# A change to a kernel

A Trainium2 kernel in raw Bass. Each change is traced through the code before it is run; then its result is given, and at the end why.

## The inputs

From the reference program:

~~~python
D_MODEL = 1024
BATCH = 1
SEQ = 1024
DEPTH = 1
CHUNK = 64
BLOCK = 128
N_META = 16
FRONT = BLOCK
META_START = FRONT - N_META
N_MIXERS = 3
SB_DIM = 128
SB_HEADS = D_MODEL // SB_DIM
DIFF_DIM = 128
DIFF_HEADS = D_MODEL // (2 * DIFF_DIM)
SWA_DIM = 64
SWA_Q_HEADS = D_MODEL // SWA_DIM
SWA_KV_HEADS = SWA_Q_HEADS // 8
SWA_GROUP = SWA_Q_HEADS // SWA_KV_HEADS
WINDOW = 128
WINDOW_CHUNKS = WINDOW // CHUNK
D_FF = 2816
ROPE_THETA = 10000.0
RMS_EPS = 1e-5
NEG = -1e30
HI = lax.Precision.HIGHEST
kernel_name = "hybrid_stickbreak_diff_swa_macaron"
_drawn_inputs = setup_inputs
def setup_inputs(seed: int = 0) -> dict:
    key = jax.random.key(seed)
    ks = jax.random.split(key, 19)
    n_sb = len(range(0, DEPTH, N_MIXERS))
    n_diff = len(range(1, DEPTH, N_MIXERS))
    n_swa = len(range(2, DEPTH, N_MIXERS))
    def normal(k, shape, scale):
        return scale * jax.random.normal(k, shape, jnp.float32)
    def gain(k, shape):
        return 1.0 + 0.02 * jax.random.normal(k, shape, jnp.float32)
    swa_cols = (SWA_Q_HEADS + 2 * SWA_KV_HEADS) * SWA_DIM
    return {
        "x": normal(ks[0], (BATCH, SEQ, D_MODEL), 1.0),
        "meta_tokens": normal(ks[1], (N_META, D_MODEL), 1.0),
        "ffn1_norm": gain(ks[2], (DEPTH, D_MODEL)),
        "ffn1_w_in": normal(ks[3], (DEPTH, D_MODEL, 2 * D_FF), D_MODEL ** -0.5),
        "ffn1_w_out": normal(ks[4], (DEPTH, D_FF, D_MODEL), D_FF ** -0.5),
        "mix_norm": gain(ks[5], (DEPTH, D_MODEL)),
        "ffn2_norm": gain(ks[6], (DEPTH, D_MODEL)),
        "ffn2_w_in": normal(ks[7], (DEPTH, D_MODEL, 2 * D_FF), D_MODEL ** -0.5),
        "ffn2_w_out": normal(ks[8], (DEPTH, D_FF, D_MODEL), D_FF ** -0.5),
        "sb_w_qkv": normal(ks[9], (n_sb, D_MODEL, 3 * SB_HEADS * SB_DIM), D_MODEL ** -0.5),
        "sb_w_o": normal(ks[10], (n_sb, SB_HEADS * SB_DIM, D_MODEL), D_MODEL ** -0.5),
        "diff_w_qkv": normal(ks[11], (n_diff, D_MODEL, 3 * DIFF_HEADS * 2 * DIFF_DIM), D_MODEL ** -0.5),
        "diff_lambda": normal(ks[12], (n_diff, 4, DIFF_DIM), 0.1),
        "diff_subln": gain(ks[13], (n_diff, 2 * DIFF_DIM)),
        "diff_w_o": normal(ks[14], (n_diff, DIFF_HEADS * 2 * DIFF_DIM, D_MODEL), D_MODEL ** -0.5),
        "swa_w_qkv": normal(ks[15], (n_swa, D_MODEL, swa_cols), D_MODEL ** -0.5),
        "swa_sinks": normal(ks[16], (n_swa, SWA_Q_HEADS), 0.5),
        "swa_w_o": normal(ks[17], (n_swa, SWA_Q_HEADS * SWA_DIM, D_MODEL), D_MODEL ** -0.5),
        "final_norm": gain(ks[18], (D_MODEL,)),
    }
def setup_inputs(seed=0):
    import zlib
    import numpy as np
    out = dict(_drawn_inputs(seed))
    spreads = {}
    factors = {'meta_tokens': 3.045,
     'ffn1_norm': 6.193,
     'mix_norm': 4.176,
     'ffn2_norm': 8.0,
     'final_norm': 2.901}
    for name, (base, spread) in spreads.items():
        noise = np.random.default_rng([zlib.crc32(name.encode()), seed]).standard_normal(out[name].shape)
        drawn = base * np.exp(spread * noise) if base else spread * noise
        out[name] = __import__('jax').numpy.asarray(drawn.astype(out[name].dtype))
    for name, factor in factors.items():
        out[name] = (out[name] * factor).astype(out[name].dtype)
    return out
~~~

## The kernel

This version passes the check below. Parts that the changes do not touch are left out, as marked.

~~~python
from contextlib import ExitStack
import concourse.bass as bass
from concourse import mybir
F32 = mybir.dt.float32
F32R = mybir.dt.float32r
ALU = mybir.AluOpType
ACT = mybir.ActivationFunctionType
P = 128
BANK = 512
FRAMES, META, D_MODEL = 1024, 16, 1024
TOKENS = FRAMES + META
KT = D_MODEL // P
D_FF = 2816
FF_PAIRS = D_FF // (2 * P)
HEADS = 8
EPS = 1e-5
Q_SCALE = float(P) ** -0.5
NEG = -1e30
# ... lines 19 to 24 stand in the diff
        q_begin, q_end = chunk * BANK, (chunk + 1) * BANK
        for tile in range(q_end // P - 1, -1, -1):
            first = min(max(tile * P, q_begin), q_end - 2 * P)
            mask = None if tile * P < q_begin else P - (tile * P - first)
            steps.append((chunk, tile, first, q_end - first, mask))
        steps.append((chunk, META_TILE, q_begin, BANK, None))
    return steps
STEPS = attention_steps()
# ... lines 33 to 51 stand in the diff
    if isinstance(value, int) and value <= 0:
        return
    engine.wait_ge(semaphore, value)
def build(nc, x, meta, gains_in, w1_in, w1_out, w2_in, w2_out, w_qkv, w_o, g_final, out):
    ctx = ExitStack()
    with ctx:
        def sbuf(name, shape, dtype):
            return ctx.enter_context(nc.sbuf_tensor(name, shape, dtype))
        def sem(name):
            return ctx.enter_context(nc.semaphore(name))
        h = sbuf("h", [P, KT, TOKENS], F32)
        u_hi = sbuf("u_hi", [P, KT, TOKENS], F32R)
        u_lo = sbuf("u_lo", [P, KT, TOKENS], F32R)
        scratch = sbuf("scratch", [P, 8192], F32)
# ... lines 66 to 70 left out
        ident = sbuf("ident", [P, P], F32)
        ones = sbuf("ones", [P, P], F32)
        gains = sbuf("gains", [P, 3, KT], F32)
        stats = sbuf("stats", [P, KT, 4], F32)
        eps = sbuf("eps", [P, 1], F32)
        psum = ctx.enter_context(nc.psum_tensor("psum", [P, 8, BANK], F32))
        def piece(arena, at, *dims):
            size = 1
            for n in dims:
                size *= n
            flat = arena[:, at:at + size]
            if len(dims) == 2:
                return flat.rearrange("p (a b) -> p a b", a=dims[0])
# ... lines 84 to 90 stand in the diff
        stage_g = piece(scratch, 0, KT, 2 * P)
        stage_u = piece(scratch, 2048, KT, 2 * P)
        stage_d = piece(scratch, 4096, 2, D_MODEL)
        silu_g = piece(scratch, 6144, 2, BANK)
        hidden = piece(scratch, 7168, 2, BANK)
# ... lines 96 to 99 left out
        v_t = piece(scratch, 6656, TOKENS)
# ... lines 101 to 108 left out
        wq = piece(work, 0, 2, KT, P)
        w_kv = piece(work, 2048, 2, KT, P)
        wo = piece(work, 4096, 2, D_MODEL)
# ... lines 112 to 119 left out
        const_set = sem("const_set")
        gains_loaded = sem("gains_loaded")
        x_loaded = [sem(f"x_loaded{i}") for i in range(4)]
        x_transposed = sem("x_transposed")
        h_low = sem("h_low")
        h_high = sem("h_high")
        norms = [{name: sem(f"norm{n}_{name}") for name in
                  ("squared", "summed", "root", "rstd", "un", "hi", "lo")} for n in range(3)]
        ffns = [{name: sem(f"ffn{n}_{name}") for name in
                 ("g_loaded", "u_loaded", "d_loaded", "g_hi", "u_hi", "d_hi", "g_split", "u_split",
                  "d_split", "gate", "up", "silu", "hidden", "hid_hi", "hid_lo", "down", "added")}
                for n in range(2)]
        a_loaded = [sem(f"a_loaded{i}") for i in range(2)]
        a_hi = sem("a_hi")
# ... lines 134 to 139 stand in the diff
        eps_set = sem("eps_set")
        exped = sem("exped")
        logged = sem("logged")
        softplused = sem("softplused")
        sp_hi_done = sem("sp_hi_done")
        sp_lo_done = sem("sp_lo_done")
        summed = sem("summed")
        completed = sem("completed")
        logw_done = sem("logw_done")
        w_done = sem("w_done")
        w_hi_done = sem("w_hi_done")
        w_lo_done = sem("w_lo_done")
        weighed = sem("weighed")
        o_hi_done = sem("o_hi_done")
        o_lo_done = sem("o_lo_done")
        gain_loaded = sem("gain_loaded")
        out_transposed = sem("out_transposed")
        out_squared = sem("out_squared")
        out_total = sem("out_total")
        out_root = sem("out_root")
        out_rstd = sem("out_rstd")
        out_scaled = sem("out_scaled")
        out_stored = [sem(f"out_stored{i}") for i in range(4)]
# ... lines 163 to 169 stand in the diff
        def norm_over(engine, n):
            engine.wait_ge(norms[n]["lo"], KT * (len(FRAME_CHUNKS) if n == 2 else len(ALL_CHUNKS)))
        block = ctx.enter_context(nc.Block())
        @block.sync
        def _(sp_eng):
            def load_x(t):
                rows = META if t == META_TILE else P
                src = meta[:, :] if t == META_TILE else x[t * P:(t + 1) * P, :]
                if t >= 4:
                    sp_eng.wait_ge(x_transposed, t - 3)
                sp_eng.dma_start(x_tiles[0:rows, t % 4, :], src).then_inc(x_loaded[t % 4], 16)
# ... lines 181 to 186 left out
            def ffn_rest(n):
                s = ffns[n]
                with sp_eng.Fori(1, FF_PAIRS) as i:
                    gate, up, down = ffn_sources(n, i)
                    sp_eng.wait_ge(s["g_split"], i)
                    sp_eng.dma_start(stage_g, gate).then_inc(s["g_loaded"], 16)
                    sp_eng.wait_ge(s["u_split"], i)
# ... lines 194 to 207 stand in the diff
            def load_a(unit, kind, head):
                slot = unit[0] % 2
                if kind == 3:
                    src = w_o[bass.ds(head * P, P), :]
                else:
                    src = w_qkv[:, bass.ds((head + kind * HEADS) * P, P)].rearrange("(k p) f -> p k f", p=P)
                dst = stage_a[:, slot, :]
                if kind != 3:
                    dst = dst.rearrange("p (k f) -> p k f", k=KT)
                wait(sp_eng, a_split, unit[0] - 1 + 4 * unit[1])
                sp_eng.dma_start(dst, src).then_inc(a_loaded[slot], 16)
# ... lines 219 to 244 left out
        def _(pool):
# ... lines 246 to 261 left out
                def split_gate_up(turn):
                    pool.wait_ge(s["g_hi"], turn + 1)
                    nc.gpsimd.tensor_tensor(wg[:, 1], stage_g, wg[:, 0].bitcast(F32), ALU.subtract)\
                        .then_inc(s["g_split"], 1)
                    pool.wait_ge(s["u_hi"], turn + 1)
                    nc.gpsimd.tensor_tensor(wu[:, 1], stage_u, wu[:, 0].bitcast(F32), ALU.subtract)\
                        .then_inc(s["u_split"], 1)
# ... lines 269 to 286 left out
            def head(hd, last):
                for s in range(SLOTS):
                    if s < S:
                        n, rows = STEPS[s][3], META if STEPS[s][1] == META_TILE else P
                        pool.wait_ge(sp_hi_done, S * hd + s + 1)
                        nc.gpsimd.tensor_tensor(sp_lo[0:rows, s % 2, 0:n], sp[0:rows, s % 3, 0:n],
                                                sp_hi[0:rows, s % 2, 0:n].bitcast(F32), ALU.subtract)\
                            .then_inc(sp_lo_done, 1)
                    if 2 <= s < S + 2:
                        t = s - 2
                        n, rows = STEPS[t][3], META if STEPS[t][1] == META_TILE else P
                        pool.wait_ge(w_hi_done, S * hd + t + 1)
                        nc.gpsimd.tensor_tensor(w_lo[0:rows, t % 2, 0:n], wf[0:rows, t % 2, 0:n],
                                                w_hi[0:rows, t % 2, 0:n].bitcast(F32), ALU.subtract)\
# ... lines 301 to 307 stand in the diff
                else:
                    split_weights((5, hd), 3)
                    split_weights((6, hd), 1)
# ... lines 311 to 313 left out
            with pool.Fori(0, HEADS - 1) as hd:
                head(hd, last=False)
            head(HEADS - 1, last=True)
# ... lines 317 to 329 stand in the diff
                    wait(act, s["summed"], m - 2)
                    nc.scalar.activation(sq[:, m % 3, 0:cols], h[:, kt, at:at + cols], ACT.Square)\
                        .then_inc(s["squared"], 1)
                def root(c):
                    cols = chunks[c][1]
                    act.wait_ge(s["summed"], KT * (c + 1))
                    if c >= 2:
                        act.wait_ge(s["un"], KT * (c - 1))
                    nc.scalar.activation(rstd[:, c % 2, 0:cols], psum[:, NORM_BANK + c, 0:cols], ACT.Sqrt,
                                         scale=1.0 / D_MODEL, bias=eps[:, 0:1]).then_inc(s["root"], 1)
                def hi(c, kt):
                    m, (at, cols) = c * KT + kt, chunks[c]
                    act.wait_ge(s["un"], m + 1)
# ... lines 343 to 352 stand in the diff
                    hi(0, kt)
                for c in range(1, len(chunks)):
# ... lines 355 to 360 stand in the diff
                act.wait_ge(s["g_loaded"], 16 * turn + 16)
                nc.scalar.activation(wg[:, 0], stage_g, ACT.Copy).then_inc(s["g_hi"], 1)
                act.wait_ge(s["u_loaded"], 16 * turn + 16)
                nc.scalar.activation(wu[:, 0], stage_u, ACT.Copy).then_inc(s["u_hi"], 1)
            def ffn(n, chunks):
                s = ffns[n]
                per_turn = 2 * len(chunks)
                def turn(i, last):
                    for c, (at, cols) in enumerate(chunks):
                        for ft in range(2):
# ... lines 371 to 377 left out
                            if m == 0:
                                act.wait_ge(s["d_loaded"], 16 * i + 16)
                                nc.scalar.activation(wd[:, 0], stage_d, ACT.Copy).then_inc(s["d_hi"], 1)
                    if not last:
                        split_gate_up(n, i + 1)
# ... lines 383 to 392 stand in the diff
                index = unit[0] + 4 * unit[1]
                src = stage_a[:, unit[0] % 2, :]
                if kind != 3:
                    src = src.rearrange("p (k f) -> p k f", k=KT)
                act.wait_ge(a_loaded[unit[0] % 2], 16 * (unit[0] // 2 + 1) + 32 * unit[1])
                nc.scalar.activation(dst[:, 0], src, ACT.Copy).then_inc(a_hi, 1)
            def head(hd, first, last):
# ... lines 400 to 418 stand in the diff
                        _, tile, _, n, _ = STEPS[s]
                        rows = META if tile == META_TILE else P
                        z, z_sb, e = psum[0:rows, s % 2, 0:n], zs[0:rows, s % 4, 0:n], sp[0:rows, s % 3, 0:n]
                        act.wait_ge(scored, S * hd + s + 1)
                        wait(act, w_done, S * hd + (s - 3 if s >= 4 else 0))
                        nc.scalar.activation(z_sb, z, ACT.Copy).then_inc(z_read, 1)
                        wait(act, sp_lo_done, S * hd + (s - 2 if s >= 3 else 0))
                        nc.scalar.activation(e, z, ACT.Abs).then_inc(z_read, 1)
                        act.wait_ge(z_read, 2 * (S * hd + s + 1))
                        nc.scalar.activation(e, e, ACT.Exp, scale=-1.0).then_inc(exped, 1)
                        act.wait_ge(exped, S * hd + s + 1)
                        nc.scalar.activation(e, e, ACT.Ln, bias=1.0).then_inc(logged, 1)
                    if 2 <= s < S + 2:
                        t = s - 2
                        n, rows = STEPS[t][3], META if STEPS[t][1] == META_TILE else P
                        act.wait_ge(logw_done, S * hd + t + 1)
# ... lines 435 to 468 stand in the diff
                for half in range(2):
                    m = 2 * t + half
                    act.wait_ge(out_transposed, m + 1)
                    wait(act, out_squared, m - 1)
                    nc.scalar.activation(square_out[:, m % 2, :], psum[:, m % 8, :], ACT.Square,
                                         accum_out=stats[:, t, half:half + 1]).then_inc(out_squared, 1)
                act.wait_ge(out_total, t + 1)
                nc.scalar.activation(stats[:, t, 3:4], stats[:, t, 2:3], ACT.Sqrt, scale=1.0 / D_MODEL,
                                     bias=eps[:, 0:1]).then_inc(out_root, 1)
        @block.vector
        def _(dve):
            nc.vector.memset(eps[:], EPS).then_inc(eps_set, 1)
# ... lines 481 to 487 stand in the diff
                def lo(c, kt):
                    m, (at, cols) = c * KT + kt, chunks[c]
                    dve.wait_ge(s["hi"], m + 1)
                    nc.vector.tensor_tensor(u_lo[:, kt, at:at + cols], un[:, m % 3, 0:cols],
                                            u_hi[:, kt, at:at + cols].bitcast(F32), ALU.subtract)\
                        .then_inc(s["lo"], 1)
                for c, (at, cols) in enumerate(chunks):
                    dve.wait_ge(s["root"], c + 1)
                    nc.vector.reciprocal(rstd[:, c % 2, 0:cols], rstd[:, c % 2, 0:cols]).then_inc(s["rstd"], 1)
                    dve.wait_ge(s["rstd"], c + 1)
                    for kt in range(KT):
                        m = c * KT + kt
                        wait(dve, s["lo"], m - 2)
                        nc.vector.scalar_tensor_tensor(out=un[:, m % 3, 0:cols], in0=h[:, kt, at:at + cols],
                                                       scalar=gains[:, n, kt:kt + 1], in1=rstd[:, c % 2, 0:cols],
                                                       op0=ALU.mult, op1=ALU.mult).then_inc(s["un"], 1)
                        if kt:
                            lo(c, kt - 1)
                    lo(c, KT - 1)
                norm_over(dve, n)
            def ffn(n, chunks):
                s = ffns[n]
                per_turn, adds = 2 * len(chunks), KT * len(chunks)
                with dve.Fori(0, FF_PAIRS) as i:
# ... lines 512 to 525 left out
                    for c, (at, cols) in enumerate(chunks):
                        for dt in range(KT):
                            m = c * KT + dt
                            dve.wait_ge(s["down"], adds * i + m + 1)
# ... lines 530 to 559 stand in the diff
                        t = s - 2
                        chunk, tile, at, n, _ = STEPS[t]
                        rows = META if tile == META_TILE else P
                        at -= chunk * BANK
                        dve.wait_ge(summed, S * hd + t + 1)
# ... lines 565 to 567 left out
                    if s < S:
# ... lines 569 to 573 left out
                        dve.wait_ge(softplused, S * hd + s + 1)
                        if s >= 2 and STEPS[s - 2][1] == META_TILE:
                            dve.wait_ge(summed, S * hd + s - 1)
# ... lines 577 to 579 left out
                    if 2 <= s < S + 2:
                        t = s - 2
                        n, rows = STEPS[t][3], META if STEPS[t][1] == META_TILE else P
                        dve.wait_ge(w_done, S * hd + t + 1)
# ... lines 584 to 607 stand in the diff
            dve.wait_ge(h_high, META_TILE + 1)
            norm(0, ALL_CHUNKS)
# ... lines 610 to 621 stand in the diff
            dve.wait_ge(gain_loaded, 16)
            def scale_rows(t):
# ... lines 624 to 641 left out
        def _(pe):
            def product(dst, w_halves, x_halves, start, stop):
                (wh, wl), (xh, xl) = w_halves, x_halves
# ... lines 645 to 665 stand in the diff
                        nc.tensor.matmul(psum[:, NORM_BANK + c, 0:cols], ones[:], sq[:, m % 3, 0:cols],
                                         start=kt == 0, stop=kt == KT - 1).then_inc(s["summed"], 1)
            def ffn(n, chunks):
                s = ffns[n]
                per_turn, adds = 2 * len(chunks), KT * len(chunks)
                with pe.Fori(0, FF_PAIRS) as i:
                    for c, (at, cols) in enumerate(chunks):
                        pe.wait_ge(norms[n * 2]["lo"], KT * (c + 1))
# ... lines 674 to 688 left out
                    for c, (at, cols) in enumerate(chunks):
                        pe.wait_ge(s["hid_lo"], per_turn * i + 2 * c + 2)
                        for dt in range(KT):
# ... lines 692 to 695 left out
                            for ft in range(2):
                                last = product(psum[:, 4 + m % 4, 0:cols], (wd[:, 0, ft, d], wd[:, 1, ft, d]),
# ... lines 698 to 741 stand in the diff
                    keys = slice(tile * P, tile * P + rows)
# ... lines 743 to 749 stand in the diff
                    last = product(dst, (k[:, 0, keys], k[:, 1, keys]), (q[:, 0, at:at + n], q[:, 1, at:at + n]),
                                   start=True, stop=mask_at is None)
                    if mask_at is not None:
                        last = nc.tensor.matmul(psum[:, t % 2, 0:2 * P], ident_r[:], mask[:, mask_at:mask_at + 2 * P],
                                                start=False, stop=True, skip_group_check=True)
                    last.then_inc(scored, 1)
                def running_sum(t, triangle, start, stop):
                    chunk, tile, at, n, _ = STEPS[t]
                    rows = META if tile == META_TILE else P
                    at -= chunk * BANK
                    dst = psum[:, 2 + chunk, at:at + n]
# ... lines 761 to 764 left out
                def weigh(t):
                    chunk, tile, at, n, _ = STEPS[t]
                    rows = META if tile == META_TILE else P
# ... lines 768 to 820 stand in the diff
            for t in range(FRAMES // P):
                if t >= 4:
                    pe.wait_ge(out_scaled, 2 * (t - 3))
                for kt in range(KT):
                    last = nc.tensor.transpose(psum[:, (2 * t + kt // 4) % 8, (kt % 4) * P:(kt % 4 + 1) * P],
                                               h[:, kt, t * P:(t + 1) * P], ident[:])
                    if kt % 4 == 3:
                        last.then_inc(out_transposed, 1)
def kernel(**inputs):
# ... lines 830 to 833 left out
    gains = np.stack([np.asarray(inputs[name][0]).reshape(KT, P).T for name in ("ffn1_norm", "mix_norm", "ffn2_norm")],
# ... lines 835 to 848 left out
~~~

## The check

Each version is built for the chip and then run in the instruction-level simulator with its race detector on. The run must end, and the outputs must be finite and agree with the reference within bounds. A version can fail by a data race, a semaphore race, a deadlock, NaN or inf, wrong values, a read of memory that it has not written, or a refusal by the build. The simulator fills memory that was never written with NaN and refuses most reads of bytes that still belong to an earlier tile. The race detector takes semaphore waits and drains, with what follows from them, as order. Queue order serves between TensorE's matmuls and transposes, except in the row-tile case below; on another engine it does not order a compute instruction's write after an earlier compute instruction's read, whatever the distance. It also counts as data races, when nothing orders them, two engines on one PSUM bank and 32-partition quadrant, reads included; two matmuls from different row tiles of one tiling mode into one bank and quadrant; and two Pool instructions in which different Q7 cores both read or both write the same 16 partitions, the cores being counted from each operand's start partition. A wait on an engine's compute instruction covers its earlier compute instructions. Most reads of SBUF or PSUM bytes last written under another tensor's name are refused, padding included.

## Change 1, to the kernel above

~~~diff
--- before.py
+++ after.py
@@ -19,6 +19,7 @@
 ALL_CHUNKS = [(0, 348), (348, 348), (696, 344)]
 FRAME_CHUNKS = [(0, BANK), (BANK, BANK)]
 META_TILE = FRAMES // P
+X_TILES = [range(0, 3), range(3, 6), range(6, META_TILE + 1)]
 def attention_steps():
     steps = []
     for chunk in (1, 0):
@@ -33,19 +34,21 @@
 S = len(STEPS)
 COMPLETIONS = sum(tile != META_TILE for _, tile, _, _, _ in STEPS)
 LAST_OF_CHUNK = {chunk: max(t for t in range(S) if STEPS[t][0] == chunk) for chunk in (0, 1)}
-SLOTS = S + 3
-G_V, G_Q1, G_K, G_VT, G_Q0, G_O = 0, 3, 4, 7, 10, 11
-GROUPS_FIRST, GROUPS = 11, 27
+SLOTS = S + 4
+G_Q1, G_K, G_VT, G_O = 0, 1, 4, 7
+O_GROUPS, V_GROUPS = 16, 3
+Q0_BANK, O_BANK = 6, 7
 VT_GROUPS = [(0, 4), (4, 8), (8, 9)]
-Q0_SLOTS = 4
-def o_groups(slot, place):
-    if slot < Q0_SLOTS:
-        return []
-    if slot < Q0_SLOTS + 4:
-        return [2 * (slot - Q0_SLOTS) + place]
-    return [8 + slot - 8] if place == 1 and slot < 16 else []
+V_SLOT = S + 1
+OLD_GROUPS = V_GROUPS + G_O + V_GROUPS
+GROUPS = G_O + O_GROUPS + V_GROUPS
+def first_v_group(first):
+    return G_O if first else G_O + O_GROUPS
 def group_base(h):
-    return 0 if isinstance(h, int) and h == 0 else GROUPS * h - (GROUPS - GROUPS_FIRST)
+    return V_GROUPS if isinstance(h, int) and h == 0 else GROUPS * h - (GROUPS - OLD_GROUPS)
+GROUPS_BEFORE_LAST_O = GROUPS * HEADS - (GROUPS - OLD_GROUPS) - V_GROUPS
+def bank_of(g):
+    return 6 + (g + 1) % 2
 def completions_before(t):
     return sum(STEPS[s][1] != META_TILE for s in range(t))
 def wait(engine, semaphore, value):
@@ -84,7 +87,7 @@
             if len(dims) == 3:
                 return flat.rearrange("p (a b c) -> p a b c", a=dims[0], b=dims[1])
             return flat
-        x_tiles = piece(scratch, 4096, 4, D_MODEL)
+        x_tiles = piece(scratch, 0, 4, D_MODEL)
         sq = piece(scratch, 4096, 3, BANK)
         rstd = piece(scratch, 5632, 2, BANK)
         un = piece(scratch, 6656, 3, BANK)
@@ -134,6 +137,8 @@
         a_split = sem("a_split")
         grouped = sem("grouped")
         evacuated = sem("evacuated")
+        q0_grouped = sem("q0_grouped")
+        q0_evacuated = sem("q0_evacuated")
         proj_hi = sem("proj_hi")
         scored = sem("scored")
         z_read = sem("z_read")
@@ -163,7 +168,7 @@
         CONSTANTS = 8
         NORM_BANK = 3
         def attention_over(engine):
-            engine.wait_ge(evacuated, GROUPS_FIRST + GROUPS * (HEADS - 1) + 16)
+            engine.wait_ge(evacuated, GROUPS_BEFORE_LAST_O + O_GROUPS)
         def ffn_over(engine, n):
             chunks = len(ALL_CHUNKS) if n == 0 else len(FRAME_CHUNKS)
             engine.wait_ge(ffns[n]["added"], FF_PAIRS * chunks * KT)
@@ -194,14 +199,14 @@
                     sp_eng.dma_start(stage_u, up).then_inc(s["u_loaded"], 16)
                     sp_eng.wait_ge(s["d_split"], i)
                     sp_eng.dma_start(stage_d, down).then_inc(s["d_loaded"], 16)
-            for t in range(4):
+            load_x(0)
+            sp_eng.dma_start(gains[:], gains_in[:, :, :]).then_inc(gains_loaded, 16)
+            for t in range(1, META_TILE + 1):
                 load_x(t)
             gate, up, down = ffn_sources(0, 0)
+            sp_eng.wait_ge(x_transposed, META_TILE + 1)
             sp_eng.dma_start(stage_g, gate).then_inc(ffns[0]["g_loaded"], 16)
-            for t in range(4, 9):
-                load_x(t)
             sp_eng.dma_start(stage_u, up).then_inc(ffns[0]["u_loaded"], 16)
-            sp_eng.dma_start(gains[:], gains_in[:, :, :]).then_inc(gains_loaded, 16)
             sp_eng.wait_ge(norms[0]["lo"], len(ALL_CHUNKS) * KT)
             sp_eng.dma_start(stage_d, down).then_inc(ffns[0]["d_loaded"], 16)
             ffn_rest(0)
@@ -301,7 +306,7 @@
                             .then_inc(w_lo_done, 1)
                     if s == 5 and not last:
                         split_weights((3, hd), 2)
-                    if s == 7 and not last:
+                    if s == 9 and not last:
                         split_weights((4, hd), 0)
                 if last:
                     split_weights((3, hd), 3)
@@ -317,13 +322,15 @@
             ffn(1)
         @block.scalar
         def _(act):
-            for t in range(9):
-                cols = META if t == META_TILE else P
-                act.wait_ge(x_transposed, t + 1)
-                b = (2 * t + 1) % 8
-                src = psum[:, b, :].rearrange("p (k c) -> p k c", k=4)[:, :, 0:cols]
-                nc.scalar.activation(h[:, 4:8, t * P:t * P + cols], src, ACT.Copy).then_inc(h_high, 1)
-            def norm(n, chunks, meanwhile):
+            def take_high(c):
+                for t in X_TILES[c]:
+                    cols = META if t == META_TILE else P
+                    act.wait_ge(x_transposed, t + 1)
+                    src = psum[:, 6 * (t % 2) + 1, :].rearrange("p (k c) -> p k c", k=4)[:, :, 0:cols]
+                    nc.scalar.activation(h[:, 4:8, t * P:t * P + cols], src, ACT.Copy).then_inc(h_high, 1)
+                act.wait_ge(h_high, X_TILES[c][-1] + 1)
+                act.wait_ge(h_low, X_TILES[c][-1] + 1)
+            def norm(n, chunks, before_chunk, meanwhile):
                 s = norms[n]
                 def square(c, kt):
                     m, (at, cols) = c * KT + kt, chunks[c]
@@ -343,10 +350,12 @@
                     nc.scalar.activation(u_hi[:, kt, at:at + cols], un[:, m % 3, 0:cols], ACT.Copy)\
                         .then_inc(s["hi"], 1)
                 for c in (0, 1):
+                    before_chunk(c)
                     for kt in range(KT):
                         square(c, kt)
-                meanwhile()
                 root(0)
+                if len(chunks) > 2:
+                    before_chunk(2)
                 for kt in range(KT):
                     if len(chunks) > 2:
                         square(2, kt)
@@ -355,6 +364,8 @@
                     root(c)
                     for kt in range(KT):
                         hi(c, kt)
+                    if c == 1:
+                        meanwhile()
                 norm_over(act, n)
             def split_gate_up(n, turn):
                 s = ffns[n]
@@ -383,10 +394,8 @@
                 with act.Fori(0, FF_PAIRS - 1) as i:
                     turn(i, last=False)
                 turn(FF_PAIRS - 1, last=True)
-            act.wait_ge(h_low, 9)
-            act.wait_ge(h_high, 9)
             act.wait_ge(eps_set, 1)
-            norm(0, ALL_CHUNKS, lambda: split_gate_up(0, 0))
+            norm(0, ALL_CHUNKS, take_high, lambda: split_gate_up(0, 0))
             ffn(0, ALL_CHUNKS)
             def split_weights(unit, kind):
                 dst = (wq, w_kv, w_kv, wo)[kind]
@@ -400,19 +409,19 @@
                 base = group_base(hd)
                 def group_ready(g):
                     act.wait_ge(grouped, base + g + 1)
-                group_ready(G_V + 2)
+                act.wait_ge(grouped, base)
                 split_weights((2, 0) if first else (6, hd - 1), 1)
                 group_ready(G_Q1)
-                nc.scalar.activation(q[:, 0, BANK:], psum[:, 6 + G_Q1 % 2, :], ACT.Copy, scale=Q_SCALE)\
+                nc.scalar.activation(q[:, 0, BANK:], psum[:, bank_of(G_Q1), :], ACT.Copy, scale=Q_SCALE)\
                     .then_inc(proj_hi, 1)
                 for c, (at, cols) in enumerate(ALL_CHUNKS):
                     group_ready(G_K + c)
-                    nc.scalar.activation(k[:, 0, at:at + cols], psum[:, 6 + (G_K + c) % 2, 0:cols], ACT.Copy)\
+                    nc.scalar.activation(k[:, 0, at:at + cols], psum[:, bank_of(G_K + c), 0:cols], ACT.Copy)\
                         .then_inc(proj_hi, 1)
                 for c, (t0, t1) in enumerate(VT_GROUPS):
                     rows = META if t0 == META_TILE else P
                     group_ready(G_VT + c)
-                    src = psum[0:rows, 6 + (G_VT + c) % 2, 0:(t1 - t0) * P].rearrange("p (t d) -> p t d", d=P)
+                    src = psum[0:rows, bank_of(G_VT + c), 0:(t1 - t0) * P].rearrange("p (t d) -> p t d", d=P)
                     nc.scalar.activation(v[0:rows, 0, t0:t1, :], src, ACT.Copy).then_inc(proj_hi, 1)
                 for s in range(SLOTS):
                     if s < S:
@@ -435,34 +444,34 @@
                         wait(act, w_lo_done, S * hd + (t - 1 if t >= 2 else 0))
                         nc.scalar.activation(wf[0:rows, t % 2, 0:n], zs[0:rows, t % 4, 0:n], ACT.Exp)\
                             .then_inc(w_done, 1)
-                    if s == Q0_SLOTS - 1:
-                        group_ready(G_Q0)
-                        nc.scalar.activation(q[:, 0, 0:BANK], psum[:, 6 + G_Q0 % 2, :], ACT.Copy, scale=Q_SCALE)\
+                    if s == KT - 1:
+                        act.wait_ge(q0_grouped, hd + 1)
+                        nc.scalar.activation(q[:, 0, 0:BANK], psum[:, Q0_BANK, :], ACT.Copy, scale=Q_SCALE)\
                             .then_inc(proj_hi, 1)
                     if s == 5 and not last:
                         split_weights((3, hd), 2)
-                    if s == 7 and not last:
+                    if s == 9 and not last:
                         split_weights((4, hd), 0)
-                    for chunk, slot in ((1, LAST_OF_CHUNK[1] + 4), (0, SLOTS - 1)):
+                    for chunk, slot in ((1, LAST_OF_CHUNK[1] + 5), (0, SLOTS - 1)):
                         if s == slot:
                             act.wait_ge(weighed, S * hd + LAST_OF_CHUNK[chunk] + 1)
                             nc.scalar.activation(o[:, 0, chunk * BANK:(chunk + 1) * BANK], psum[:, 4 + chunk, :],
                                                  ACT.Copy).then_inc(o_hi_done, 1)
                 if not first:
-                    group_ready(GROUPS - 1)
+                    group_ready(G_O + O_GROUPS - 1)
                 split_weights((3, hd) if last else (5, hd), 3)
             def split_first_weights():
                 split_weights((0, 0), 2)
                 split_weights((1, 0), 0)
             ffn_over(act, 0)
-            norm(1, ALL_CHUNKS, split_first_weights)
+            norm(1, ALL_CHUNKS, lambda c: None, split_first_weights)
             nc.scalar.preload_act_table_set("natural_log_exp_and_others")
             head(0, first=True, last=False)
             with act.Fori(1, HEADS - 1) as hd:
                 head(hd, first=False, last=False)
             head(HEADS - 1, first=False, last=True)
             attention_over(act)
-            norm(2, FRAME_CHUNKS, lambda: split_gate_up(1, 0))
+            norm(2, FRAME_CHUNKS, lambda c: None, lambda: split_gate_up(1, 0))
             ffn(1, FRAME_CHUNKS)
             ffn_over(act, 1)
             for t in range(FRAMES // P):
@@ -481,7 +490,7 @@
             for t in range(META_TILE + 1):
                 cols = META if t == META_TILE else P
                 dve.wait_ge(x_transposed, t + 1)
-                src = psum[:, (2 * t) % 8, :].rearrange("p (k c) -> p k c", k=4)[:, :, 0:cols]
+                src = psum[:, 6 * (t % 2), :].rearrange("p (k c) -> p k c", k=4)[:, :, 0:cols]
                 nc.vector.tensor_copy(h[:, 0:4, t * P:t * P + cols], src).then_inc(h_low, 1)
             def norm(n, chunks):
                 s = norms[n]
@@ -530,30 +539,30 @@
                             nc.vector.scalar_tensor_tensor(out=h[:, dt, at:at + cols], in0=psum[:, 4 + m % 4, 0:cols],
                                                            scalar=0.5, in1=h[:, dt, at:at + cols],
                                                            op0=ALU.mult, op1=ALU.add).then_inc(s["added"], 1)
-            def head(hd, first):
+            def take_v(c, groups_before):
+                at, cols = ALL_CHUNKS[c]
+                dve.wait_ge(grouped, groups_before + c + 1)
+                nc.vector.tensor_copy(v_t[:, at:at + cols], psum[:, bank_of(G_O + c), 0:cols]).then_inc(evacuated, 1)
+            def head(hd, first, last):
                 base = group_base(hd)
                 def group_ready(g):
                     dve.wait_ge(grouped, base + g + 1)
-                def lo(dst, src, hi, scale=None):
+                def lo(dst, src, hi, scale=None, freed=evacuated):
                     if scale is None:
                         done = nc.vector.tensor_tensor(dst, src, hi.bitcast(F32), ALU.subtract)
                     else:
                         done = nc.vector.scalar_tensor_tensor(out=dst, in0=src, scalar=scale, in1=hi.bitcast(F32),
                                                               op0=ALU.mult, op1=ALU.subtract)
-                    done.then_inc(evacuated, 1)
-                for c, (at, cols) in enumerate(ALL_CHUNKS):
-                    group_ready(G_V + c)
-                    nc.vector.tensor_copy(v_t[:, at:at + cols], psum[:, 6 + (G_V + c) % 2, 0:cols])\
-                        .then_inc(evacuated, 1)
+                    done.then_inc(freed, 1)
                 dve.wait_ge(proj_hi, 8 * hd + 1)
-                lo(q[:, 1, BANK:], psum[:, 6 + G_Q1 % 2, :], q[:, 0, BANK:], Q_SCALE)
+                lo(q[:, 1, BANK:], psum[:, bank_of(G_Q1), :], q[:, 0, BANK:], Q_SCALE)
                 for c, (at, cols) in enumerate(ALL_CHUNKS):
                     dve.wait_ge(proj_hi, 8 * hd + 2 + c)
-                    lo(k[:, 1, at:at + cols], psum[:, 6 + (G_K + c) % 2, 0:cols], k[:, 0, at:at + cols])
+                    lo(k[:, 1, at:at + cols], psum[:, bank_of(G_K + c), 0:cols], k[:, 0, at:at + cols])
                 for c, (t0, t1) in enumerate(VT_GROUPS):
                     rows = META if t0 == META_TILE else P
                     dve.wait_ge(proj_hi, 8 * hd + 5 + c)
-                    src = psum[0:rows, 6 + (G_VT + c) % 2, 0:(t1 - t0) * P].rearrange("p (t d) -> p t d", d=P)
+                    src = psum[0:rows, bank_of(G_VT + c), 0:(t1 - t0) * P].rearrange("p (t d) -> p t d", d=P)
                     lo(v[0:rows, 1, t0:t1, :], src, v[0:rows, 0, t0:t1, :])
                 for s in range(SLOTS):
                     if 2 <= s < S + 2:
@@ -584,24 +593,24 @@
                         wait(dve, weighed, S * hd + (t - 1 if t >= 2 else 0))
                         nc.vector.tensor_copy(w_hi[0:rows, t % 2, 0:n], wf[0:rows, t % 2, 0:n])\
                             .then_inc(w_hi_done, 1)
-                    if s == Q0_SLOTS - 1:
+                    if s == KT - 1:
                         dve.wait_ge(proj_hi, 8 * hd + 8)
-                        lo(q[:, 1, 0:BANK], psum[:, 6 + G_Q0 % 2, :], q[:, 0, 0:BANK], Q_SCALE)
-                    for place in (0, 1):
-                        if not first:
-                            for g in o_groups(s, place):
-                                group_ready(G_O + g)
-                                add_output(g)
-                    for chunk, slot in ((1, LAST_OF_CHUNK[1] + 4), (0, SLOTS - 1)):
+                        lo(q[:, 1, 0:BANK], psum[:, Q0_BANK, :], q[:, 0, 0:BANK], Q_SCALE, q0_evacuated)
+                    if s < O_GROUPS and not first:
+                        group_ready(G_O + s)
+                        add_output(s, O_BANK)
+                    if V_SLOT <= s < V_SLOT + V_GROUPS and not last:
+                        take_v(s - V_SLOT, base + first_v_group(first))
+                    for chunk, slot in ((1, LAST_OF_CHUNK[1] + 5), (0, SLOTS - 1)):
                         if s == slot:
                             cols = slice(chunk * BANK, (chunk + 1) * BANK)
                             dve.wait_ge(o_hi_done, 2 * hd + 2 - chunk)
                             nc.vector.tensor_tensor(o[:, 1, cols], psum[:, 4 + chunk, :], o[:, 0, cols].bitcast(F32),
                                                     ALU.subtract).then_inc(o_lo_done, 1)
-            def add_output(g):
+            def add_output(g, bank):
                 dt, chunk = g % KT, 1 - g // KT
                 cols = slice(chunk * BANK, (chunk + 1) * BANK)
-                nc.vector.tensor_tensor(h[:, dt, cols], psum[:, 6 + (G_O + g) % 2, :], h[:, dt, cols], ALU.add)\
+                nc.vector.tensor_tensor(h[:, dt, cols], psum[:, bank, :], h[:, dt, cols], ALU.add)\
                     .then_inc(evacuated, 1)
             dve.wait_ge(gains_loaded, 16)
             dve.wait_ge(h_low, META_TILE + 1)
@@ -610,12 +619,15 @@
             ffn(0, ALL_CHUNKS)
             ffn_over(dve, 0)
             norm(1, ALL_CHUNKS)
-            head(0, first=True)
-            with dve.Fori(1, HEADS) as hd:
-                head(hd, first=False)
-            for g in range(16):
-                dve.wait_ge(grouped, group_base(HEADS) + g + 1)
-                add_output(g)
+            for c in range(V_GROUPS):
+                take_v(c, 0)
+            head(0, first=True, last=False)
+            with dve.Fori(1, HEADS - 1) as hd:
+                head(hd, first=False, last=False)
+            head(HEADS - 1, first=False, last=True)
+            for g in range(O_GROUPS):
+                dve.wait_ge(grouped, GROUPS_BEFORE_LAST_O + g + 1)
+                add_output(g, 6 + g % 2)
             attention_over(dve)
             norm(2, FRAME_CHUNKS)
             ffn(1, FRAME_CHUNKS)
@@ -645,21 +657,23 @@
                 nc.tensor.matmul(dst, wh, xh, start=start, stop=False, skip_group_check=True)
                 nc.tensor.matmul(dst, wh, xl, start=False, stop=False, skip_group_check=True)
                 return nc.tensor.matmul(dst, wl, xh, start=False, stop=stop, skip_group_check=True)
-            pe.wait_ge(const_set, CONSTANTS)
-            for t in range(META_TILE + 1):
-                rows = META if t == META_TILE else P
-                pe.wait_ge(x_loaded[t % 4], 16 * (t // 4 + 1))
-                if t >= 4:
-                    pe.wait_ge(h_low, t - 3)
-                    pe.wait_ge(h_high, t - 3)
-                for kt in range(KT):
-                    dst = psum[:, (2 * t + kt // 4) % 8, (kt % 4) * P:(kt % 4) * P + rows]
-                    last = nc.tensor.transpose(dst, x_tiles[0:rows, t % 4, kt * P:(kt + 1) * P],
-                                               ident[0:rows, 0:rows])
-                last.then_inc(x_transposed, 1)
+            def transpose_x(c):
+                for t in X_TILES[c]:
+                    rows = META if t == META_TILE else P
+                    pe.wait_ge(x_loaded[t % 4], 16 * (t // 4 + 1))
+                    if t >= 2:
+                        pe.wait_ge(h_low, t - 1)
+                        pe.wait_ge(h_high, t - 1)
+                    for kt in range(KT):
+                        dst = psum[:, 6 * (t % 2) + kt // 4, (kt % 4) * P:(kt % 4) * P + rows]
+                        last = nc.tensor.transpose(dst, x_tiles[0:rows, t % 4, kt * P:(kt + 1) * P],
+                                                   ident[0:rows, 0:rows])
+                    last.then_inc(x_transposed, 1)
             def norm(n, chunks):
                 s = norms[n]
                 for c, (_, cols) in enumerate(chunks):
+                    if n == 0:
+                        transpose_x(c)
                     for kt in range(KT):
                         m = c * KT + kt
                         pe.wait_ge(s["squared"], m + 1)
@@ -698,44 +712,39 @@
                                                (hid_hi[:, ft, at:at + cols], hid_lo[:, ft, at:at + cols]),
                                                start=ft == 0, stop=ft == 1)
                             last.then_inc(s["down"], 1)
-            def output_group(g):
+            def output_group(g, bank):
                 dt, chunk = g % KT, 1 - g // KT
                 cols, d = slice(chunk * BANK, (chunk + 1) * BANK), slice(dt * P, (dt + 1) * P)
-                product(psum[:, 6 + (G_O + g) % 2, :], (wo[:, 0, d], wo[:, 1, d]),
+                product(psum[:, bank, :], (wo[:, 0, d], wo[:, 1, d]),
                         (o[:, 0, cols], o[:, 1, cols]), start=True, stop=True).then_inc(grouped, 1)
-            def head(hd, first):
+            def project(bank, w, at, cols, kts, done):
+                for kt in kts:
+                    last = product(psum[:, bank, 0:cols], (w[:, 0, kt, :], w[:, 1, kt, :]),
+                                   (u_hi[:, kt, at:at + cols], u_lo[:, kt, at:at + cols]),
+                                   start=kt == 0, stop=kt == KT - 1)
+                if kts[-1] == KT - 1:
+                    last.then_inc(done, 1)
+            def project_v(c):
+                project(bank_of(G_O + c), w_kv, *ALL_CHUNKS[c], range(KT), grouped)
+            def head(hd, first, last):
                 base = group_base(hd)
                 def bank_free(g):
-                    wait(pe, evacuated, base + (g - 1 if g else 0))
-                def project(g, w, at, cols, kts=range(KT)):
-                    for kt in kts:
-                        last = product(psum[:, 6 + g % 2, 0:cols], (w[:, 0, kt, :], w[:, 1, kt, :]),
-                                       (u_hi[:, kt, at:at + cols], u_lo[:, kt, at:at + cols]),
-                                       start=kt == 0, stop=kt == KT - 1)
-                    if kts[-1] == KT - 1:
-                        last.then_inc(grouped, 1)
+                    pe.wait_ge(evacuated, base + g - 1)
                 units = 4 * hd
-                pe.wait_ge(a_split, units if not first else 1)
-                for c, (at, cols) in enumerate(ALL_CHUNKS):
-                    pe.wait_ge(norms[1]["lo"], KT * (c + 1))
-                    bank_free(G_V + c)
-                    project(G_V + c, w_kv, at, cols)
                 bank_free(G_Q1)
-                pe.wait_ge(a_split, units + 1 if not first else 2)
-                project(G_Q1, wq, BANK, BANK)
+                pe.wait_ge(a_split, 2 if first else units + 1)
+                project(bank_of(G_Q1), wq, BANK, BANK, range(KT), grouped)
                 pe.wait_ge(a_split, units + 3)
                 for c, (at, cols) in enumerate(ALL_CHUNKS):
                     bank_free(G_K + c)
-                    project(G_K + c, w_kv, at, cols)
+                    project(bank_of(G_K + c), w_kv, at, cols, range(KT), grouped)
                 for c, (t0, t1) in enumerate(VT_GROUPS):
                     bank_free(G_VT + c)
-                    if c == 0:
-                        pe.wait_ge(evacuated, base + 3)
                     for t in range(t0, t1):
                         rows = META if t == META_TILE else P
-                        dst = psum[0:rows, 6 + (G_VT + c) % 2, (t - t0) * P:(t - t0 + 1) * P]
-                        last = nc.tensor.transpose(dst, v_t[:, t * P:t * P + rows], ident[:])
-                    last.then_inc(grouped, 1)
+                        dst = psum[0:rows, bank_of(G_VT + c), (t - t0) * P:(t - t0 + 1) * P]
+                        done = nc.tensor.transpose(dst, v_t[:, t * P:t * P + rows], ident[:])
+                    done.then_inc(grouped, 1)
                 def score(t):
                     _, tile, at, n, mask_at = STEPS[t]
                     rows = META if tile == META_TILE else P
@@ -743,7 +752,7 @@
                     if t == 0:
                         pe.wait_ge(evacuated, base + G_VT)
                     if t == LAST_OF_CHUNK[1] + 1:
-                        pe.wait_ge(evacuated, base + G_Q0 + 1)
+                        pe.wait_ge(q0_evacuated, hd + 1)
                     if t >= 2:
                         pe.wait_ge(z_read, 2 * (S * hd + t - 1))
                     dst = psum[0:rows, t % 2, 0:n]
@@ -768,53 +777,60 @@
                     at -= chunk * BANK
                     start = t == 0 or STEPS[t - 1][0] != chunk
                     if t == 0:
-                        pe.wait_ge(evacuated, base + G_Q0)
+                        pe.wait_ge(evacuated, base + G_O)
                     if start:
                         wait(pe, o_lo_done, 2 * hd - chunk)
                     pe.wait_ge(w_lo_done, S * hd + t + 1)
                     product(psum[:, 4 + chunk, at:at + n], (v[0:rows, 0, tile, :], v[0:rows, 1, tile, :]),
                             (w_hi[0:rows, t % 2, 0:n], w_lo[0:rows, t % 2, 0:n]),
                             start=start, stop=tile == META_TILE).then_inc(weighed, 1)
-                def other(s, place):
-                    if s < Q0_SLOTS:
-                        kt = 2 * s + place
-                        if kt == 0:
-                            bank_free(G_Q0)
-                        project(G_Q0, wq, 0, BANK, range(kt, kt + 1))
-                    if first:
-                        return
-                    for g in o_groups(s, place):
-                        if g == 0:
-                            pe.wait_ge(a_split, units + 2)
-                            pe.wait_ge(o_lo_done, 2 * hd)
-                        bank_free(G_O + g)
-                        output_group(g)
                 for s in range(SLOTS):
                     if s < S:
                         score(s)
-                    other(s, 0)
+                    if s < KT:
+                        if s == 0:
+                            pe.wait_ge(evacuated, base + G_VT + 2)
+                        project(Q0_BANK, wq, 0, BANK, range(s, s + 1), q0_grouped)
                     t = s - 2
                     if 0 <= t < S:
                         start = t == 0 or STEPS[t - 1][0] != STEPS[t][0]
                         pe.wait_ge(sp_lo_done, S * hd + t + 1)
                         running_sum(t, tri, start, STEPS[t][1] == META_TILE).then_inc(summed, 1)
-                    other(s, 1)
+                    if 0 <= s - 4 < S:
+                        weigh(s - 4)
+                    if s < O_GROUPS and not first:
+                        if s == 0:
+                            pe.wait_ge(a_split, units + 2)
+                            pe.wait_ge(o_lo_done, 2 * hd)
+                        pe.wait_ge(evacuated, base + G_O + s)
+                        output_group(s, O_BANK)
                     if 0 <= t < S and STEPS[t][1] != META_TILE:
                         pe.wait_ge(logw_done, S * hd + t + 1)
                         running_sum(t, tri_rest, False, False).then_inc(completed, 1)
-                    if 0 <= s - 3 < S:
-                        weigh(s - 3)
+                    if V_SLOT <= s < V_SLOT + V_GROUPS and not last:
+                        if s == V_SLOT:
+                            pe.wait_ge(a_split, units + 4)
+                            pe.wait_ge(q0_evacuated, hd + 1)
+                        bank_free(first_v_group(first) + s - V_SLOT)
+                        project_v(s - V_SLOT)
+            pe.wait_ge(const_set, CONSTANTS)
             norm(0, ALL_CHUNKS)
             ffn(0, ALL_CHUNKS)
             norm(1, ALL_CHUNKS)
-            head(0, first=True)
-            with pe.Fori(1, HEADS) as hd:
-                head(hd, first=False)
+            pe.wait_ge(a_split, 1)
+            for c in range(V_GROUPS):
+                pe.wait_ge(norms[1]["lo"], KT * (c + 1))
+                wait(pe, evacuated, c - 1)
+                project_v(c)
+            head(0, first=True, last=False)
+            with pe.Fori(1, HEADS - 1) as hd:
+                head(hd, first=False, last=False)
+            head(HEADS - 1, first=False, last=True)
             pe.wait_ge(a_split, 4 * HEADS)
             pe.wait_ge(o_lo_done, 2 * HEADS)
-            for g in range(16):
-                wait(pe, evacuated, group_base(HEADS) + (g - 1 if g else 0))
-                output_group(g)
+            for g in range(O_GROUPS):
+                pe.wait_ge(evacuated, GROUPS_BEFORE_LAST_O + (g - 1 if g else 0))
+                output_group(g, 6 + g % 2)
             norm(2, FRAME_CHUNKS)
             ffn(1, FRAME_CHUNKS)
             ffn_over(pe, 1)
~~~

### Trace

1. Hunks in order.
   - Constants: `X_TILES`, `SLOTS` S+3→S+4, groups renumbered, `Q0_BANK`=6, `O_BANK`=7, `V_SLOT`=S+1, new base formula.
   - `x_tiles` moves from scratch 4096 to 0.
   - Semaphores `q0_grouped` and `q0_evacuated` are added; `attention_over` gets a new value.
   - Sync: all x loads come first, then `stage_g` and `stage_u` after `x_transposed` 9.
   - Pool: the q split moves from slot 7 to 9.
   - Scalar: `take_high` per chunk, `meanwhile` after chunk 1, Q0 at slot 7, o copies at `LAST_OF_CHUNK[1] + 5` and slot 17.
   - Vector: x in banks 0/6, `take_v`, Q0 release on its own semaphore, one add per slot, final adds in banks 6/7.
   - Tensor: `transpose_x` inside `norm`, V projected in slots 15..17, Q0 in slots 0..7, weigh delayed to s-4, one output group per slot.

2. Scratch. `x_tiles` is 4·1024 words at 0..4096, over `stage_g` (0..2048) and `stage_u` (2048..4096). Could the first weight load overwrite an untransposed tile? `sp_eng.wait_ge(x_transposed, META_TILE + 1)` precedes both loads. `sq`, `rstd` and `un` start at 4096 and no longer meet x. `stage_d` at 4096 still waits for `norms[0]["lo"]` 24. Tile 4 reuses slot 0 after `x_transposed` 1, tile 8 after 5.

3. Norm 0 data. Chunk 0 covers columns 0..348, and tiles 0..2 cover 0..384. Chunk 1 ends at 696; tiles up to 5 end at 768. Chunk 2 needs tiles up to 8. `take_high(c)` ends with waits on `h_high` and `h_low` of 3, 6, 9, so each square reads written h. DVE reads h in its norm only after `h_low` 9 and `h_high` 9.

4. Norm 0 banks. Even tiles use banks 0,1 and odd tiles 6,7; sums use 3,4,5. Tile 2 waits for both counts ≥1, tile 8 ≥7, which frees the bank of tile t-2. DVE reads 0/6 while ACT reads 1/7, so the two never share one. PE's FFN use of bank 0 waits for `lo`, and DVE passed both counts of 9 before that.

5. Is there a cycle in norm 0? PE: tiles 0-2, sum 0, tiles 3-5, sum 1, tiles 6-8, sum 2. ACT: take 0, squares 0, take 1, squares 1, `root(0)` (needs `summed` 8), take 2, then square(2) alternating with hi(0). DVE takes tiles without ACT, then waits for `h_high` 9, which ACT reaches without any `un`. No cycle. `meanwhile` waits only for `g_loaded` and `u_loaded`, which hang on `x_transposed` 9. In norms 1 and 2 it previously stood before `root(0)`, so its loads did not need the norm's end, and later placement asks nothing new.

6. Counts. Chunk 1 has tiles 7..0 plus meta = 9 steps, chunk 0 has 4+1 = 5; S=14, SLOTS=18, V_SLOT=15. Head 0 has base 3 and 7+3 groups, giving 13; `group_base(1)` = 26-13 = 13. Head 1: 7+16+3 = 26, giving 39 = `group_base(2)`. Head 7: base 169, +23 = 192 = 208-13-3 = `GROUPS_BEFORE_LAST_O`. The end is 208. On DVE, each group adds one to `evacuated`; Q0 goes to `q0_evacuated`.

7. Banks per head. V: 6,7,6. Q1: 7. K: 6,7,6. VT: 7,6,7. Q0: 6. O: 7. `bank_free(g)` waits for base+g-1, so group g-2 is out. For Q1 that is base-1, the previous V1 in bank 7; for K0 it is base, V2 in bank 6. Q0 at slot 0 waits for base+6, so VT group 5 (bank 6) is out. O(s) waits for base+7+s, everything before it. V0 waits for `q0_evacuated` as well; V1 (g=24) waits for base+23, so O15 has left bank 7; V2 waits for base+24, V0. In head 0, V1 (g=8) waits for base+7, VT 6. All hold.

8. The removed `pe.wait_ge(evacuated, base + 3)` guarded v_t. Who writes v_t before the transposes? Three `take_v`, all counted below base; `bank_free(G_VT)` waits for base+3, which covers them. The next `take_v` waits for a later `grouped`, after the transposes have read v_t. Whether v_t at 6656..7696 meets another live scratch piece lies in left-out lines; nothing printed puts one there.

9. Weights. Unit counts: v of the next head reaches units+4, q units+1, wo units+2, k units+3. V at slot 15 waits for `units + 4`. The v split at slot 5 follows `scored` of this head, after the K projections. k overwrites w_kv after `act.wait_ge(grouped, base)`, all three V groups. The q split at slot 9 follows `scored` for step 9, behind the last Q0 product in slot 7; slot 7 would have been too early and was moved. wo is replaced after `group_ready(G_O + O_GROUPS - 1)`. Pool's low halves wait for `a_hi` in its split, whose body is left out but unchanged, and the order v, q, wo, k is kept.

10. Weigh at s-4. DVE's w_hi for t waits for `weighed` S·hd+t-1, so step t-2 has been read from slot t%2. At slot s that is weigh(s-4), which PE issues in slot s before `output_group(s)`. ACT's wf and zs waits count splits and exponentials and do not depend on the delay.

11. Could slot s lock? PE slot 7: score, Q0 kt 7, running_sum(5), weigh(3), O7 (waits for add 6 of DVE slot 6), then completed (waits for logw 5, first in DVE slot 7). DVE slot 7: logw 5, split 7, w_hi 5 (needs weigh(3), already issued), Q0 low, add 7. ACT slot 7 takes Q0 after its exp. PE slot 9's `q0_evacuated` needs DVE slot 7 only. Slot 15: weigh(11), O15, V0; DVE: w_hi 13, add 15, take_v 0. Slot 17: weigh(13), V2; ACT o copy; DVE take_v 2, then o low. No cycle.

12. o buffer. Chunk 1 is overwritten at slot 13 after weigh(8) in PE slot 12; groups 0..7, its readers, were issued in slots 0..7. Chunk 0 at slot 17 follows weigh(13), after O15. The Trainium skill's tensor engine page has matmuls completing in program order, so those waits cover the earlier reads. Bank 5 restarts after `o_lo_done` 2hd-1, bank 4 after 2hd.

13. Accumulation. The skill's PSUM page says `first_mm` clears bits over the whole bank. Q0 stays open in bank 6 for slots 0..7, while the others write 0-5 and 7, so its partial sum keeps its bits.

14. Ends. Prologue V2 waits for `evacuated` 1, from DVE after norm 1, which needs no further PE work. Final groups use banks 6+g%2: g=1 waits for 192 (O15 out of bank 7), g=2 for 193. Q0 of head 7 was released before score 9. In Python, `last` is reassigned only inside nested functions (the transposes use `done`), and `add_output` is defined before the first call of a head.

15. Weighing. No printed line leaves an unordered access, a miscount or a cycle. The riskiest new access is V0 into bank 6 after Q0, closed by `pe.wait_ge(q0_evacuated, hd + 1)`; next is O in the single bank 7, closed by `base + G_O + s`. What remains is hidden aliasing of v_t. The forecast is a pass.

Verdict before the run: it passes the check (chance of passing: 86 in 100).

### Result

The version passed the check.

## Why change 1 passed

A near version failed with a data race:

~~~text
PsumBankConflict: PSUM bank conflict (core 0): DVE READ(psum) and the earlier PE WRITE(psum) both use PSUM bank 7, partitions 0-31, and nothing orders them: the earlier instruction is PE instruction #5652 and engine DVE is only synchronized with PE instructions through #5628.
Prior Instruction I-4768 :  PE Matmult out=[dt.float32@psum_set+3584:[[4096, 128], [1, 348]]] in=[dt.float32r@u_hi_set+7628:[[8320, 128], [1, 348]], dt.float32r@work_set+3968:[[18720, 128], [1, 128]]] start_tensor_calc=False stop_tensor_calc=True tile_size=(128, 128) tile_position=(0, 0)  update:S[grouped]++1
[cut]
~~~

From that version to this one:

~~~diff
--- before.py
+++ after.py
@@ -40,5 +40,5 @@
 Q0_BANK, O_BANK = 6, 7
 VT_GROUPS = [(0, 4), (4, 8), (8, 9)]
-V_SLOT = S
+V_SLOT = S + 1
 OLD_GROUPS = V_GROUPS + G_O + V_GROUPS
 GROUPS = G_O + O_GROUPS + V_GROUPS
~~~

S is 14. With `V_SLOT = S + 1` the output groups fill slots 0 to 15. V0 is issued in slot 15 after O15, so the tensor engine raises `grouped` in the numbered order. V1 (group 24, bank 7) waits for `evacuated` base + 23. That count includes the add of O15 (group 22), so O15 has left bank 7.

With `V_SLOT = S` the issue order was O14, V0, O15, V1. `take_v(0)` waits for `grouped` base + 24, which O15 now supplied. Vector therefore ran `take_v(0)` before adding O15, and that raised `evacuated` to base + 23. V1's `bank_free` passed while O15 still stood unread in bank 7.

The message fits. The write starts at 3584 = 7·512 with 348 columns. `u_hi` offset 7628 = 7·1040 + 348 is kt 7 of chunk 1, and `work` offset 3968 is the low half of `w_kv` at kt 7. That is V1's last product; K1 has the same bank and operands, but the differing line leaves its place and its waits alone. Its 24 matmuls end at #5652, so #5628 is the last of O15. The read is likely `add_output` of O15, which the message does not name.

The bank rule is in the message and in the skill's PSUM page. The count argument comes from the code.

On a chip. No chip run of this version is shown, and a pass in the simulator leaves that open.

The trace in hindsight. Step 7 decided it: V1 at base + 23, so O15 is out of bank 7. Step 6 supplied its counts, and step 11's slot 15 order (O15, then V0) is the premise.

Step 5, "DVE takes tiles without ACT", is false: tile 2 onward needs a transpose that waits for `h_high` t-1. No cycle follows.

Step 9, "slot 7 would have been too early", is false for ACT: `act.wait_ge(q0_grouped, hd + 1)` stands before the split in that same slot.

Steps 8 (aliasing of `v_t`) and 9 (Pool's split) rested on left-out lines; the pass settles both for the simulator only.

To carry over. When groups share one counter and their slots move, list the producer's issue order across the overlapping slots and compare it with the consumer's order and the group numbers. If the three do not agree, a wait by count taken from the group numbers can pass while a group still stands unread in the bank.
